# A change to a kernel

A Trainium2 kernel in raw Bass. Each change is traced through the code before it is run; then its result is given, and at the end why.

## The inputs

From the reference program:

~~~python
D_MODEL = 1024
BATCH = 1
SEQ = 256
DEPTH = 2
REL_BUCKETS = 32
REL_MAX_EXACT = 16
REL_MAX_DIST = 128
ATTN_HEADS = 8
GLA_HEADS = 4
GLA_DK = 64
GLA_DV = 128
GLA_RANK = 16
GLA_TAU = 16.0
GLA_CHUNK = 64
SWA_HEADS = ATTN_HEADS
SWA_KV_HEADS = 2
SWA_DH = 64
SWA_WINDOW = 128
MOBA_HEADS = ATTN_HEADS
MOBA_KV_HEADS = 2
MOBA_DH = 128
MOBA_BLOCK = 256
MOBA_TOPK = 3
MOBA_Q_CHUNK = 32
EPS = 1e-6
A_WIDTH = GLA_HEADS * GLA_DV
B_WIDTH = SWA_HEADS * SWA_DH
C_WIDTH = MOBA_HEADS * MOBA_DH
EVEN_WIDTH = A_WIDTH + B_WIDTH
EVEN_SPLITS = (GLA_HEADS * GLA_DK, GLA_HEADS * GLA_DK, A_WIDTH, GLA_RANK, A_WIDTH,
               B_WIDTH, SWA_KV_HEADS * SWA_DH, SWA_KV_HEADS * SWA_DH, B_WIDTH)
EVEN_COLS = 2832
ODD_SPLITS = (C_WIDTH, MOBA_KV_HEADS * MOBA_DH, MOBA_KV_HEADS * MOBA_DH, C_WIDTH)
ODD_COLS = 2560
N_EVEN = (DEPTH + 1) // 2
N_ODD = DEPTH // 2
PLE_DIM = 256
N_EVEN_2 = (DEPTH + 1) // 2
N_ODD_2 = DEPTH // 2
DA_HEADS = 4
DA_HEAD_DIM = 64
ROPE_THETA = 500000.0
def setup_inputs(seed=0):
    out = dict(first_inputs(seed))
    for name, value in second_inputs(seed + 1).items():
        if name != "x":
            out[name + "_2"] = value
    for name, value in third_inputs(seed + 2).items():
        if name != "x":
            out[name + "_3"] = value
    return out
def setup_inputs(seed=0):
    import zlib
    import numpy as np
    out = dict(_drawn_inputs(seed))
    spreads = {}
    factors = {'c_ln_b_2': 2.748,
     'attn_norm_g_3': 2.7,
     'mla_q_norm_g_3': 8.0,
     'mla_kv_norm_g_3': 8.0,
     'ffn_norm_g_3': 4.087,
     'final_norm_g_3': 2.979}
    for name, (base, spread) in spreads.items():
        noise = np.random.default_rng([zlib.crc32(name.encode()), seed]).standard_normal(out[name].shape)
        drawn = base * np.exp(spread * noise) if base else spread * noise
        out[name] = jnp.asarray(drawn.astype(out[name].dtype))
    for name, factor in factors.items():
        out[name] = (out[name] * factor).astype(out[name].dtype)
    return out
~~~

## The kernel

This version passes the check below. Parts that the changes do not touch are left out, as marked.

~~~python
import concourse.bass as bass
from concourse import mybir
F32 = mybir.dt.float32
F32R = mybir.dt.float32r
I32 = mybir.dt.int32
U32 = mybir.dt.uint32
ALU = mybir.AluOpType
ACT = mybir.ActivationFunctionType
AX_X = mybir.AxisListType.X
ENG = mybir.EngineType
ds = bass.ds
P = 128
D = 1024
KT = D // P
SEQ = 256
NT = SEQ // P
META = 16
KEYS3 = META + SEQ
CHUNK = 2048
CW = CHUNK // KT
# ... lines 21 to 23 left out
FF = 2816
FG = FF // (2 * P)
NEXP = 8
# ... lines 27 to 37 left out
SUMMED = (NEXP - 2, NEXP - 1)
MOE_PRODUCTS = 2 + 2 * (NEXP - 1) + 4
# ... lines 40 to 45 left out
    at, table = 0, {}
# ... lines 47 to 60 left out
class Prog:
    def __init__(self, e, step):
        self.e, self.own = e, step
        self.sent, self.passed = {}, {}
# ... lines 65 to 67 left out
        other.sent, other.passed = dict(self.sent), dict(self.passed)
        other.chunk, other.again = self.chunk, AHEAD + MOE_CHUNKS
        return other
    def tell(self, ins, sem):
        ins.then_inc(sem, 1)
        self.sent[sem.num] = self.sent.get(sem.num, 0) + 1
    def told(self, sem):
        return sem, self.sent[sem.num]
    def next(self, sem, by=1):
        self.passed[sem.num] = self.passed.get(sem.num, 0) + by
        return sem, self.passed[sem.num]
    def step(self, ins):
        self.tell(ins, self.own)
    def join(self):
        self.e.wait_ge(*self.told(self.own))
def last_layer(X):
    return 1 + NEXP + (NEXP if X.again else 0)
class Flow:
    def __init__(self, nc, name):
# ... lines 87 to 89 left out
        self.high_made, self.split, self.used = sem("high_made"), sem("split"), sem("used")
        self.silu, self.acted, self.act_turned = sem("silu"), sem("acted"), sem("act_turned")
        self.act_high, self.act_low = sem("act_high"), sem("act_low")
        self.chosen, self.product, self.part_high, self.part_low = (
            sem("chosen"), sem("product_made"), sem("part_high"), sem("part_low"))
# ... lines 95 to 114 left out
        self.high = buf("high", [P, RING, CHUNK], F32R)
        self.low = buf("low", [P, RING, CHUNK], F32R)
# ... lines 117 to 121 left out
        self.xT = (buf("xT_high", [P, KT, KEYS3], F32R), buf("xT_low", [P, KT, KEYS3], F32R))
# ... lines 123 to 133 left out
        self.ps = nc.alloc_psum_tensor("ps", [P, 8, 512], F32)
# ... lines 135 to 140 left out
        self.main = Flow(nc, "chunk")
# ... lines 142 to 145 left out
        at, width = CONSTS[name]
# ... lines 147 to 150 left out
        at, width = COLS[name]
        return self.cols[:, at:at + width]
    def row(self, name):
        at, width = ROWS[name]
# ... lines 155 to 172 left out
        for half in range(2):
# ... lines 174 to 190 left out
def split_high(A, k, flow, c, i=0, halves=(0, 1)):
    slot = c % RING
    for half in halves:
        cols = slice(half * HALF, (half + 1) * HALF)
        A.e.wait_ge(flow.landed[slot][half], i * 16 + (c // RING + 1) * 16)
        if half == 0 and (type(i) is not int or c >= RING):
            A.e.wait_ge(flow.used, i * RING + (c + 1 - RING))
        A.e.copy(k.high[:, slot, cols], k.ring[:, slot, cols]).then_inc(flow.high_made, 1)
def split_low(V, k, flow, c, i=0, halves=(0, 1)):
    slot = c % RING
    for half in halves:
# ... lines 202 to 205 left out
def wait_split(T, flow, c, i=0):
    T.e.wait_ge(flow.split, i * (2 * RING) + (2 * c + 2))
def weights(k, c, lo, n):
    slot = c % RING
    return k.high[:, slot, lo:lo + n], k.low[:, slot, lo:lo + n]
def times(T, out, x, w, start, stop, **more):
# ... lines 212 to 217 stand in the diff
def split_low_next(V, k, c, halves=(0, 1)):
    if c < k.n_chunks + V.again:
# ... lines 220 to 223 left out
def turn_pe(T, k, src, tiles, k_tiles, freed="parts_low", at=0):
# ... lines 225 to 229 left out
        for n, kt in enumerate(ks):
# ... lines 231 to 239 left out
        at = 8 * ("first", "third").index(gain) + kt
        return k.both_gains[:, at:at + 1]
    return 1.0 if gain is None else k.col(gain, kt)
def turn_act(A, k, tiles, k_tiles, high, gain=None, at=0, k0=0):
# ... lines 244 to 246 left out
        for n, kt in enumerate(ks):
# ... lines 248 to 251 left out
def turn_dve(V, k, tiles, k_tiles, dst, gain=None, at=0, k0=0):
    width = sum(tiles)
    high, low = dst
    for b, ks in enumerate(turn_banks(tiles, k_tiles)):
        V.e.wait_ge(*V.next(k.s["parts_high"]))
        for n, kt in enumerate(ks):
# ... lines 258 to 261 left out
def parts_made(T, k):
    T.e.wait_ge(k.s["parts_low"], T.passed[k.s["parts_low"].num])
def preload(A, k, func):
    A.e.activation(k.small[0:1, 218:219], k.small[0:1, 216:217], func)
def newton(V, k, out, var, scratch, done=None):
# ... lines 267 to 286 left out
def banks_free(T, sem):
    T.e.wait_ge(sem, T.passed[sem.num])
def turn_columns(T, k, b, t):
    for n in range(2):
        kt = 2 * b + n
        ins = T.e.transpose(k.ps[:, 4 + b, (n * NT + t) * P:(n * NT + t + 1) * P], k.h[:, t, kt * P:(kt + 1) * P],
                            k.const("ident"))
    return ins
def turn_pair(T, k, b, turned="turned"):
    turn_columns(T, k, b, 0)
    T.tell(turn_columns(T, k, b, 1), k.s[turned])
def turn_first(T, k, turned="turned"):
    turn_pair(T, k, 0, turned)
    turn_pair(T, k, 1, turned)
def turn_last(T, k, t, turned="turned"):
    for b in (2, 3):
        ins = turn_columns(T, k, b, t)
        if t == NT - 1:
            T.tell(ins, k.s[turned])
def turn_first_dve(V, k, gain):
    turn_dve(V, k, TWO, 4, k.xT, gain, at=4)
def turn_last_dve(V, k, gain):
    turn_dve(V, k, TWO, 4, tuple(part[:, 4:8, :] for part in k.xT), gain, at=6, k0=4)
def first_products(T, k, sem, bank):
# ... lines 311 to 321 stand in the diff
        turn_last(T, k, 0)
        turn_last(T, k, 1)
    else:
# ... lines 325 to 341 stand in the diff
    T.chunk += 1
def first_pairs_pe(T, k, tiles):
    c = T.chunk
# ... lines 345 to 360 stand in the diff
            x = (high[:, kt, SEQ:KEYS3], low[:, kt, SEQ:KEYS3])
            ins = times(T, k.ps[0:META, 2, 0:CW], x, weights(k, c, kt * CW, CW), kt == 0, kt == KT - 1)
    T.tell(ins, k.main.used)
# ... lines 364 to 367 left out
        ins = A.e.activation(k.work[:, SCR + t * 512:SCR + (t + 1) * 512], k.h[:, t, cols], ACT.Square,
                             accum_out=squares_of(k, 0)[:, 2 * half + t:2 * half + t + 1])
# ... lines 370 to 382 left out
def deferred_act(A, k, gain, sem, first, last, twice=False, start=False):
    turn_act(A, k, TWO, 4, k.xT[0], gain, at=4)
    if start:
        split_high(A, k, k.main, A.chunk)
    A.e.wait_ge(sem, A.passed.get(sem.num, 0) + first)
# ... lines 388 to 414 left out
def scale_twice_dve(V, k, ahead=None):
# ... lines 416 to 418 left out
        ins = V.e.tensor_tensor(gained[:, t, :], k.h[:, t, :], k.wide[:, 0, :], ALU.mult)
# ... lines 420 to 434 left out
    V.e.wait_ge(*V.told(k.s["gained"]))
# ... lines 436 to 438 left out
    at = WIDE_ROWS.index(name)
# ... lines 440 to 461 left out
    for kt in range(KT):
        ins = T.e.transpose(k.ps[:, 7, kt * META:(kt + 1) * META], meta_of(k)[:, kt * P:(kt + 1) * P],
                            k.const("ident", META)[:, 0:META])
    T.tell(ins, k.s["meta_turned"])
def meta_parts_dve(V, k):
    scaled_rows = k.work[:, 6144 + D:6144 + D + KT * META].rearrange("p (k m) -> p k m", k=KT)
    high, low = (part[:, :, SEQ:KEYS3] for part in k.xT)
# ... lines 469 to 478 left out
    def __init__(self, k, c0, u0, n, i=0):
        par = n % 2
        self.n, self.i, self.e, self.first, self.last = n, i, n // FG, n % FG == 0, n % FG == FG - 1
        self.up = (c0 + 3 * n - 1 if n else c0, c0 + 3 * n if n else c0 + 1)
# ... lines 483 to 485 left out
        self.bank, self.turned = k.ps[:, 4 + par, :], k.ps[:, 6 + par, 0:2 * P]
        self.act = k.area(SWI, 2, 2 * P)[:, par, :]
        self.silu = k.area(SWI + 512, 2, 2 * P)[:, par, :]
        self.parts = tuple(part[:, 2 * P * par:2 * P * (par + 1)] for part in k.smallT)
# ... lines 490 to 504 left out
def dense_pe(T, k, u):
    high, low = k.xT
    flow, c0 = k.main, T.chunk
    acts = hidden_of(k)[2]
    sem, parts = k.s["added"], k.s["parts_low"]
    def products(f, c, m, kts):
        for kt in kts:
            ins = times(T, k.ps[:, 4 + f, m * SEQ:(m + 1) * SEQ], weights(k, c, kt * CW + m * P, P),
# ... lines 513 to 532 stand in the diff
        for m in range(2):
            ins = products(f, c, m, range(KT))
        ins.then_inc(flow.used, 1)
    def sums(f, t, half, c, start=False, stop=False):
        return times(T, k.ps[:, 2 * t + half, :], tuple(part[:, f, t * P:(t + 1) * P] for part in acts),
# ... lines 538 to 544 left out
    def turn_round(i, start=False):
# ... lines 546 to 549 left out
        down(1, c0 + 3, i, start).then_inc(flow.used, 1)
# ... lines 551 to 557 left out
        ins = T.e.matmul(k.ps[:, 6, t * P:(t + 1) * P], k.const("tril")[:, P - 1:P].to_broadcast([P, P]),
                         scale_rows(k)[1][:, t, :], start=True, stop=True)
    T.tell(ins, k.s["scale_spread"])
    products(1, c0 + 1, 1, range(KT)).then_inc(flow.used, 1)
# ... lines 562 to 571 left out
    down(1, c - 1, i, False).then_inc(flow.used, 1)
# ... lines 573 to 578 left out
        T.tell(sums(1, t, 0, c, stop=True), k.s["ffn_made"])
    sums(0, 0, 1, c)
    T.tell(sums(1, 0, 1, c, stop=True), k.s["ffn_made"])
# ... lines 582 to 586 left out
    sums(1, 1, 1, c, stop=True).then_inc(flow.used, 1)
    T.chunk += FFN_CHUNKS
    T.next(k.s["ffn_added"], 2)
def skip_split(A, k, flow, c, i=0):
    if type(i) is not int or c < k.n_chunks + A.again:
        split_high(A, k, flow, c, i)
def skip_split_low(V, k, flow, c, i=0):
    if type(i) is not int or c < k.n_chunks + V.again:
        split_low(V, k, flow, c, i)
def dense_act(A, k, u):
    flow, c0 = k.main, A.chunk
    places, sums, (high, low) = hidden_of(k)
# ... lines 599 to 601 left out
    def parts(f, i, last=False):
# ... lines 603 to 605 left out
        else:
            A.e.wait_ge(flow.used, i * RING + (c0 + 1 + last))
        A.e.copy(high[:, f, :], places[:, f, :]).then_inc(flow.act_high, 1)
# ... lines 609 to 625 left out
def dense_dve(V, k, u):
    flow, c0 = k.main, V.chunk
    places, sums, (high, low) = hidden_of(k)
    spread, diagonal = scale_rows(k)
    def scale(f, i, c):
        V.e.wait_ge(flow.used, i * RING + c + 1)
# ... lines 632 to 635 left out
    def parts(f, i):
        V.e.wait_ge(flow.act_high, i * 2 + (units_signalled(u) + f + 1))
        V.e.tensor_tensor(low[:, f, :], places[:, f, :], high[:, f, :].bitcast(F32), ALU.subtract).then_inc(
            flow.act_low, 1)
    V.e.wait_ge(*V.told(k.s["scaled"]))
    for t in range(NT):
        ins = V.e.tensor_scalar(diagonal[:, t, :], k.const("ident"), scale_of(k)[:, t:t + 1], None, ALU.mult)
# ... lines 643 to 666 left out
def dense_out_dve(V, k, t, half):
    if t and half:
        V.e.wait_ge(k.main.used, V.chunk)
# ... lines 670 to 674 left out
def heads_made(T, k):
    for name in ("heads_v", "heads_a"):
        if T.passed.get(k.s[name].num):
            T.e.wait_ge(k.s[name], T.passed[k.s[name].num])
# ... lines 679 to 686 left out
def attended(T, k):
    T.e.wait_ge(k.s["outed"], T.passed[k.s["outed"].num])
# ... lines 689 to 734 left out
class Steps:
# ... lines 736 to 741 left out
        self.at, self.all = (0, keys[0]), sum(keys)
# ... lines 743 to 762 left out
    def got(self, k, h):
        bank, at = self.outs[h % 2]
        return k.ps[:, bank, at:at + NT * self.dv]
def step_pe(T, k, a, s):
# ... lines 767 to 794 left out
    if 0 <= h < a.heads:
        bank, at = a.prob[h % 2]
# ... lines 797 to 818 left out
        ins = A.e.activation(L, L, ACT.Exp, bias=nmax[:, s, t:t + 1], accum_out=total[:, s, t:t + 1])
    A.tell(ins, k.s["soft"])
def spread_act(A, k, a, s):
# ... lines 822 to 824 left out
    bank, at = a.prob[h % 2]
# ... lines 826 to 828 left out
    ins = A.e.copy(k.probT[:, h % 2, 0:3, :].rearrange("p b w -> p (b w)"), k.ps[:, bank, at:at + 3 * P])
    if a.meta:
        ins = A.e.copy(k.probM[0:META, h % 2, :, :].rearrange("p b w -> p (b w)"), a.meta_rows(k))
# ... lines 832 to 834 left out
def mask_dve(V, k, a, s):
# ... lines 836 to 843 left out
    V.e.wait_ge(*V.told(k.s["masked_l"]))
# ... lines 845 to 847 left out
        ins = V.e.tensor_reduce(nmax[:, s, t:t + 1], a.row_of(k, s, t), AX_X, ALU.max, negate=True)
# ... lines 849 to 862 left out
        ins = V.e.tensor_tensor(a.out(h), got, total[:, h, :].unsqueeze(2).to_broadcast([P, NT, a.dv]), ALU.mult)
# ... lines 864 to 876 left out
def set_up_sync(k):
# ... lines 878 to 887 left out
        for half in range(2):
# ... lines 889 to 891 left out
    sp.dma_start(e.up, a["gla_up"]).then_inc(s["params"], 16)
# ... lines 893 to 919 left out
        ins = T.e.matmul(k.ps[0:8, 6 + kind, 0:BIAS], k.small[0:33, 192:200], bucket[:, kind, 0:BIAS],
                         start=True, stop=True)
# ... lines 922 to 942 left out
def chunk_pe(T, k, m, tiles, after=None, within=None, bank=None):
    c = T.chunk
    high, low = k.xT
# ... lines 946 to 950 left out
    for t, rows in enumerate(tiles):
        out = k.ps[0:rows, m % 2 if bank is None else bank, t * CW:(t + 1) * CW] if t < NT else k.ps[0:rows, 2, 0:CW]
        if t == NT and m:
            T.e.wait_ge(k.s["evac"], T.passed[k.s["evac"].num] + 1)
        for kt in range(KT):
# ... lines 956 to 964 left out
def evac_act(A, k, dst, m, func=None, at=None, r=None, bank=None):
    A.e.wait_ge(k.main.used, A.chunk + 1)
    got = k.ps[:, m % 2 if bank is None else bank, :].rearrange("p (t w) -> p t w", t=NT)
    at = m * CW if at is None else at
    if r is None:
        ins = A.e.activation(dst[:, :, at:at + CW], got, func or ACT.Copy)
    else:
        for t in range(NT):
# ... lines 973 to 989 stand in the diff
            T.chunk += 1
    if n == 7 and part == 1:
        T.next(k.s["added"], 3)
def half_dve(V, k, n):
# ... lines 994 to 996 left out
    else:
# ... lines 998 to 1008 stand in the diff
    else:
        turn_first(T, k)
        T.next(k.s["parts_low"], 2)
    for part in range(2):
        half_pe(T, k, 7, part)
# ... lines 1014 to 1051 left out
        self.up, self.downT = k.work[0:16, 4608:4864], k.work[0:16, 4864:5120]
# ... lines 1053 to 1087 left out
    for kt in range(KT):
        w = tuple(part[:, kt, :] for part in g.down_parts)
        ins = times(T, k.ps[0:16, 2, 0:SEQ], w, (k.xT[0][:, kt, 0:SEQ], k.xT[1][:, kt, 0:SEQ]), kt == 0, kt == KT - 1)
# ... lines 1091 to 1094 left out
        ins = T.e.matmul(k.ps[:, 3, t * 256:(t + 1) * 256], g.downT[:, t * P:(t + 1) * P], g.up, start=True, stop=True)
# ... lines 1096 to 1101 left out
        for pair in range(2):
# ... lines 1103 to 1135 left out
def even_pe(T, k):
# ... lines 1137 to 1169 left out
    def after10(t):
        if t == 0:
            T.e.wait_ge(*T.next(k.s["copied"]))
            T.e.wait_ge(k.s["evac"], T.passed[k.s["evac"].num] + 1)
# ... lines 1174 to 1180 left out
    jobs.pe(T, k, range(2, 3))
    T.e.wait_ge(*T.next(k.s["gla_done"]))
# ... lines 1183 to 1191 stand in the diff
    half_pe(T, k, 3, 0)
# ... lines 1193 to 1199 stand in the diff
    a, r = g.swa(k), scale_of(k)
    split_high_next(A, k, 2)
    scaled(A, k)
    evac_act(A, k, g.pr, 0, r=r)
# ... lines 1204 to 1210 left out
    A.step(A.e.activation(g.t1, g.t1, ACT.Exp, scale=-1.0))
    A.join()
    A.tell(A.e.activation(g.t1, g.t1, ACT.Ln, bias=1.0), s["logged"])
    evac_act(A, k, g.pr, 1, r=r)
# ... lines 1215 to 1217 left out
    evac_act(A, k, g.pr, 2, r=r)
# ... lines 1219 to 1221 left out
    A.e.activation(g.t2, g.b, ACT.Exp, scale=-1.0)
# ... lines 1223 to 1226 left out
    evac_act(A, k, g.pr, 3, r=r)
# ... lines 1228 to 1230 left out
    evac_act(A, k, g.pr, 4, ACT.Silu, r=r)
    split_high_next(A, k, 7)
    evac_act(A, k, g.pr, 5, ACT.Silu, r=r)
    split_high_next(A, k, 8)
    evac_act(A, k, g.pr, 6, ACT.Silu, r=r)
    A.e.wait_ge(*A.next(s["gla_made"]))
    for b in range(2):
        ins = A.e.copy(k.mix[:, :, 0:512].rearrange("p t (h u e) -> p t h u e", h=2, u=2)[:, :, :, b, :],
                       k.ps[:, 4 + b, :].rearrange("p (h t e) -> p t h e", h=2, t=NT))
    A.tell(ins, s["copied"])
    split_high_next(A, k, 9)
    evac_act(A, k, g.pr, 7, ACT.Silu, r=r)
# ... lines 1243 to 1245 left out
    evac_act(A, k, g.pr, 8, r=r)
    split_high_next(A, k, 11)
    evac_act(A, k, g.pr, 9, r=r)
    jobs_act(A, k, g.swa_jobs, SWA_BANKS, range(2))
    split_high_next(A, k, 12)
    evac_act(A, k, g.pr, 10, r=r)
    jobs_act(A, k, g.swa_jobs, SWA_BANKS, range(2, 3))
    turn_act(A, k, TWO, 4, k.xT[0], at=1)
# ... lines 1254 to 1266 left out
def even_dve(V, k):
    g, ps, s = Even(k), k.ps, k.s
# ... lines 1269 to 1274 left out
        ins = V.e.scalar_tensor_tensor(g.t2[:, t, :], g.z[:, t, :], scale_of(k)[:, t:t + 1], g.b_up, ALU.mult, ALU.add)
# ... lines 1276 to 1296 left out
    V.e.wait_ge(*V.told(s["cleared"]))
    mask = k.const("tri").bitcast(U32).unsqueeze(1).to_broadcast([P, NT, P])
    for h in range(4):
        ins = V.e.copy_predicated(g.attT[:, h], mask, g.out(k, h).rearrange("p (t c) -> p t c", t=NT))
# ... lines 1301 to 1305 left out
        for pair in range(2):
# ... lines 1307 to 1359 left out
def odd_pe(T, k):
# ... lines 1361 to 1387 left out
    T.e.wait_ge(k.s["outed"], T.passed[k.s["outed"].num] + 1)
# ... lines 1389 to 1397 stand in the diff
    step_pe(T, k, a, 8)
    half_pe(T, k, 2, 0)
    half_pe(T, k, 2, 1)
    step_pe(T, k, a, 9)
    half_pe(T, k, 3, 0)
# ... lines 1403 to 1409 stand in the diff
    a = o.steps(k)
# ... lines 1411 to 1618 left out
def mixer_pe(T, k):
# ... lines 1620 to 1635 left out
    T.e.wait_ge(k.s["evac"], T.passed[k.s["evac"].num] + 1)
# ... lines 1637 to 1643 left out
    chunk_pe(T, k, 11, TWO)
    T.e.wait_ge(*T.next(k.s["mixed"]))
# ... lines 1646 to 1657 stand in the diff
    zT, bT, cT = conv_of(k)
    c0, r = A.chunk, scale_of(k)
# ... lines 1660 to 1690 left out
def mixer_dve(V, k):
# ... lines 1692 to 1718 left out
    V.e.wait_ge(*V.told(k.s["outed"]))
# ... lines 1720 to 1763 left out
def ple_gate_pe(T, k, m):
    c = T.chunk
    high, low = k.xT
# ... lines 1767 to 1773 left out
def ple_last_gate_pe(T, k):
    c = T.chunk
    high, low = k.xT
# ... lines 1777 to 1799 left out
def ple_pe(T, k, sem):
    p_tm, pT, gate, tmp = ple_of(k)
    T.tell(first_products(T, k, sem, 0), k.main.used)
# ... lines 1803 to 1813 left out
def ple_act(A, k, gain, twice=False):
    p_tm, pT, gate, tmp = ple_of(k)
    c0 = A.chunk
    def sigmoid(m):
        A.e.wait_ge(k.main.used, A.chunk + 1)
# ... lines 1819 to 1823 left out
    def pair(b):
# ... lines 1825 to 1840 left out
    added = A.passed.get(k.s["prod_out"].num, 0)
    A.e.wait_ge(k.s["prod_out"], added + 2)
# ... lines 1843 to 1854 left out
def ple_dve(V, k, gain):
# ... lines 1856 to 1858 left out
    def out(n):
# ... lines 1860 to 1863 left out
        else:
            V.e.wait_ge(k.main.used, c0 + 3)
# ... lines 1866 to 1869 left out
    def pair(b):
        V.e.wait_ge(*V.next(k.s["parts_high"]))
# ... lines 1872 to 1896 left out
def spatial_pe(T, k):
# ... lines 1898 to 1913 left out
            meta_pe(T, k)
# ... lines 1915 to 1928 stand in the diff
    mu, var, r = k.small[:, 0:2], k.small[:, 4:6], k.small[:, 8:10]
    c0 = A.chunk
    def evac(n):
        evac_act(A, k, z, n, ACT.Gelu, (n + 4) % 8 * CW, scale_of(k))
# ... lines 1933 to 1946 left out
    A.e.wait_ge(*A.told(k.s["evac"]))
# ... lines 1948 to 1966 left out
def spatial_dve(V, k):
# ... lines 1968 to 1980 left out
    V.e.wait_ge(*V.told(k.s["centred"]))
# ... lines 1982 to 1997 left out
    def groups(pair):
        V.e.wait_ge(*V.next(k.s["gated_mm"]))
        V.e.wait_ge(k.s["evac"], evac + 5 + pair)
# ... lines 2001 to 2044 left out
def router_operand_act(A, k, half):
    xs = Route(k).xs
    A.e.wait_ge(k.s["heads_turned"], A.next(k.s["heads_turned"], 2)[1] - 1)
# ... lines 2048 to 2052 left out
def router_operand_dve(V, k, half):
    xs = Route(k).xs
    V.e.wait_ge(*V.next(k.s["heads_turned"], 2))
# ... lines 2056 to 2060 left out
def route_pe(T, k):
    r, ps, s = Route(k), k.ps, k.s
    def scores(kts):
        for t in range(NT):
            for kt in kts:
                ins = T.e.matmul(ps[:, 3, t * 8:(t + 1) * 8], r.xs[:, kt, t * P:(t + 1) * P], r.rw[:, kt, :],
                                 start=(t == 0 and kt == 0), stop=(kt == KT - 1), skip_group_check=True)
# ... lines 2068 to 2079 stand in the diff
    T.e.wait_ge(*T.next(s["chosen_made"]))
    T.e.matmul(ps[:, 0, 0:16], k.const("upto"), r.chosen.rearrange("p t e -> p (t e)"), start=True, stop=True)
    T.tell(T.e.matmul(ps[:, 0, 8:16], r.ones, r.chosen[:, 0, :], start=False, stop=True, skip_group_check=True),
           s["counted"])
    T.e.matmul(ps[:, 1, 0:8], r.ones, r.chosen[:, 0, :], start=True, stop=False)
    T.tell(T.e.matmul(ps[:, 1, 0:8], r.ones, r.chosen[:, 1, :], start=False, stop=True), s["counted"])
    T.e.wait_ge(*T.next(s["normed"]))
def route_act(A, k):
# ... lines 2088 to 2090 left out
    A.e.wait_ge(s["added"], A.passed[s["added"].num] + 6)
    A.step(square_act(A, k, 0))
    preload(A, k, ACT.Sqrt)
    router_operand_act(A, k, 1)
    A.e.wait_ge(*A.next(s["added"], 8))
# ... lines 2096 to 2106 stand in the diff
    r, ps, s, sm = Route(k), k.ps, k.s, k.small
    experts = k.const("experts")
    V.e.memset(r.ones, 1.0)
    V.step(V.e.memset(r.place, 0.0))
# ... lines 2111 to 2132 left out
    V.tell(V.e.tensor_tensor(d, d, scale_of(k), ALU.mult), s["diff"])
    V.e.wait_ge(*V.next(s["counted"]))
# ... lines 2135 to 2143 stand in the diff
                                            r.place[:, t, 0:NEXP], ALU.is_equal, ALU.mult))
    V.join()
# ... lines 2146 to 2166 left out
    for t in range(NT):
        V.step(V.e.tensor_scalar(r.gates[:, t, :], experts, r.idf[:, t, 0:1], rr[:, t:t + 1], ALU.is_equal, ALU.mult))
        V.step(V.e.tensor_scalar(r.pick[:, t, :], experts, r.idf[:, t, 1:2], e1[:, t:t + 1], ALU.is_equal, ALU.mult))
        V.join()
        V.step(V.e.tensor_tensor(r.gates[:, t, :], r.gates[:, t, :], r.pick[:, t, :], ALU.add))
# ... lines 2172 to 2178 stand in the diff
        self.sel, self.spread = k.area(1024, NT, P), k.spread
        self.weighted = k.area(4096, NEXP * NT, P)
        self.chosen = self.weighted
# ... lines 2182 to 2191 left out
def slot_tokens(k, u):
    return tuple(part[:, :, u * SLOTS:(u + 1) * SLOTS] for part in k.xT)
def by_half(rows, half):
    return rows[:, 4 * half:4 * half + 4, :]
def out_parts(k, e, half):
    return tuple(by_half(part, half) for part in slot_tokens(k, e % 2))
# ... lines 2198 to 2203 left out
def moe_pe(T, k, flow, c0, u0, read=None):
# ... lines 2205 to 2225 left out
    def up(g, j, turned=None):
        c = g.up[j]
        wait_split(T, flow, c, g.i)
        x = slot_tokens(k, g.e % 2)
        for n in range(KT // 2):
            if n == 2 and turned is not None:
                turn(turned)
# ... lines 2233 to 2238 stand in the diff
            ins = T.e.transpose(g.turned[:, f * P:(f + 1) * P], g.act[:, f * P:(f + 1) * P], ident)
        ins.then_inc(flow.act_turned, 1)
    def down(g, c, i, last=False):
# ... lines 2242 to 2246 left out
        for f, half in order:
            ins = times(T, ps[:, 2 * (g.e % 2) + half, :], tuple(part[:, f * P:(f + 1) * P] for part in g.parts),
                        weights(k, c, f * D + half * 512, 512), g.first and f == 0, g.last and f == 1,
                        skip_group_check=True)
            if last and (f, half) == (1, 0):
                T.tell(ins, flow.half_down)
        ins.then_inc(flow.used, 1)
# ... lines 2254 to 2266 left out
    def one(g):
        before = Round(k, c0, u0, g.n - 1, g.i)
        if g.first:
            T.e.wait_ge(*T.next(flow.part_low, 2))
# ... lines 2271 to 2280 left out
    else:
        T.e.wait_ge(*T.next(flow.chosen))
        gather(2, 0)
        gather(3, 1)
    more = None
    if read is not None:
        T.e.wait_ge(*T.next(k.s["routed"]))
# ... lines 2288 to 2307 stand in the diff
def moe_act(A, k, flow, c0, u0, read=None):
    m, ps, more = Moe(k), k.ps, None
    def high(u, bank, n):
        A.e.wait_ge(*A.next(flow.product))
# ... lines 2312 to 2315 left out
    def gates(n):
        A.e.wait_ge(*A.next(flow.w_turned))
        if n > SUMMED[0]:
            A.e.wait_ge(*A.told(flow.gates_made))
# ... lines 2320 to 2324 left out
    def silu(g):
        A.e.wait_ge(flow.used, g.i * RING + (g.up[1] + 1))
        A.e.activation(g.silu, g.hidden[:, 0, :], ACT.Silu).then_inc(flow.silu, 1)
    def parts(g):
        A.e.wait_ge(flow.act_turned, g.count())
        A.e.copy(g.parts[0], g.turned).then_inc(flow.act_high, 1)
    def keep(e, n):
        A.e.wait_ge(flow.used, c0 + 3 * n + 2)
        A.tell(A.e.copy(m.out(e), ps[:, 2 * (e % 2):2 * (e % 2) + 2, :].rearrange("p b w -> p (b w)")), flow.kept)
    def beside(e, r):
# ... lines 2335 to 2339 left out
        if e == NEXP - 1 and r == NEXP + 2:
            A.e.wait_ge(*A.told(flow.gates_made))
# ... lines 2342 to 2360 left out
    if read is not None:
        A.e.wait_ge(*A.next(k.s["routed"]))
        more = read()
# ... lines 2364 to 2371 left out
    A.e.wait_ge(flow.used, c0 + MOE_CHUNKS)
    rows(SUMMED[1], out_sums(k, SUMMED[1]), 1)
    return more
def moe_dve(V, k, flow, c0, u0, gates, place, read=None):
    m, ps, more = Moe(k), k.ps, None
# ... lines 2377 to 2384 left out
    def low(u, bank, n):
        V.e.wait_ge(*V.next(flow.part_high))
# ... lines 2387 to 2391 left out
    def rows(e, src):
        for half in range(2):
            high, low_part = out_parts(k, e, half)
            V.e.wait_ge(*V.next(flow.part_high))
# ... lines 2396 to 2425 left out
    def parts(g):
        V.e.wait_ge(flow.act_high, g.count())
        V.e.tensor_tensor(g.parts[1], g.turned, g.parts[0].bitcast(F32), ALU.subtract).then_inc(flow.act_low, 1)
# ... lines 2429 to 2459 left out
    if read is not None:
        V.e.wait_ge(*V.told(k.s["routed"]))
        more = read()
# ... lines 2463 to 2520 left out
def block2_pe(T, k):
# ... lines 2522 to 2526 left out
    more = moe_pe(T, k, k.main, T.chunk, 1, lambda: overflow(k, ENG.PE))
    T.chunk += MOE_CHUNKS
    return more
def block2_act(A, k):
# ... lines 2531 to 2539 left out
    more = moe_act(A, k, k.main, A.chunk, 1, lambda: overflow(k, ENG.Activation))
    A.chunk += MOE_CHUNKS
    return more
def block2_dve(V, k):
# ... lines 2544 to 2558 left out
    more = moe_dve(V, k, k.main, V.chunk, 1, r.gates, r.place, lambda: overflow(k, ENG.DVE))
# ... lines 2560 to 2617 left out
def evac3_act(A, k, b3, m, mat=None, width=CW):
    A.e.wait_ge(k.main.used, A.chunk + 1)
# ... lines 2620 to 2644 left out
def index_dve(V, k, b3, heads):
    for h in heads:
        V.e.wait_ge(*V.next(k.s["relu_made"]))
        if h:
            V.e.wait_ge(*V.told(k.s["idx_added"]))
# ... lines 2650 to 2659 left out
def choose_dve(V, k, b3, s):
    at = (0, b3.keys[0])
    if s == 0:
        V.join()
        V.e.wait_ge(*V.told(k.s["idx_added"]))
# ... lines 2665 to 2685 left out
def small_norm_act(A, k, b3):
    ss, r = k.small[:, 12:17], k.small[:, 20:25]
    preload(A, k, ACT.Sqrt)
    A.e.wait_ge(*A.told(k.s["evac"]))
# ... lines 2690 to 2710 left out
def ukv_pe(T, k, b3):
# ... lines 2712 to 2718 left out
    T.e.wait_ge(k.s["evac"], T.passed[k.s["evac"].num] + 2)
    for n in range(2):
        x = tuple(part[:, 0, 2 * P:KEYS3] for part in b3.ckvT)
        ins = times(T, meta_kv(k, n), x, weights(k, c, n * 512, 512), True, True)
    T.tell(ins, k.main.used)
    T.chunk += 1
def meta_kv(k, n):
    return k.ps[0:META, (7, 2)[n], :]
# ... lines 2727 to 2738 stand in the diff
        T.next(k.s["small_out"], 3)
def between_pe(T, k, b3, mla, dsa):
    c, evac = T.chunk, k.s["evac"]
    high, low = k.xT
    def products(t, rows, kts):
        out = k.ps[0:rows, 1, t * CW:(t + 1) * CW] if t < NT else k.ps[0:rows, 2, 0:CW]
        for kt in kts:
            x = (high[:, kt, t * P:t * P + rows], low[:, kt, t * P:t * P + rows])
            ins = times(T, out, x, weights(k, c, kt * CW, CW), kt == 0, kt == KT - 1)
        return ins
# ... lines 2749 to 2754 left out
    T.e.wait_ge(k.s["masked_l"], T.passed[k.s["masked_l"].num] + len(mla.score))
# ... lines 2756 to 2770 left out
def block3_pe(T, k):
# ... lines 2772 to 2784 left out
    T.e.wait_ge(*T.next(k.s["index_roped"]))
# ... lines 2786 to 2792 stand in the diff
    for rows, src in ((META, b3.meta_rows[:, 160:224]), (P, b3.pr[:, 0, 160:224]), (P, b3.pr[:, 1, 160:224])):
# ... lines 2794 to 2801 left out
    def after5(t):
# ... lines 2803 to 2805 left out
        if t == 1:
            T.e.wait_ge(*T.next(k.s["mla_roped"]))
            T.e.wait_ge(k.s["small_out"], T.passed[k.s["small_out"].num])
            mla_jobs.pe(T, k, range(6))
        if t == 2:
            mla_jobs.pe(T, k, range(6, 12))
            T.e.wait_ge(k.s["relu_made"], T.passed[k.s["relu_made"].num])
# ... lines 2813 to 2824 left out
    chunk_pe(T, k, 6, TWO, after6)
# ... lines 2826 to 2843 stand in the diff
    b3 = Third(k)
# ... lines 2845 to 2866 left out
    A.e.wait_ge(k.main.used, A.chunk + 1)
# ... lines 2868 to 2921 left out
    A.e.wait_ge(k.main.used, A.chunk + 1)
# ... lines 2923 to 3026 left out
def gathers_pool(G, k, turn):
    m, flow, r, first = Moe(k), k.main, Route(k), 1 - turn
    product = turn * MOE_PRODUCTS
# ... lines 3030 to 3070 left out
def experts_pool(G, k):
    scatter_pool(G, k)
    G.e.wait_ge(*G.next(k.s["routed"]))
    more = overflow(k, ENG.Pool)
# ... lines 3075 to 3108 left out
def tensor_program(k):
    T = Prog(k.nc.tensor, None)
    block1_pe(T, k)
    more = block2_pe(T, k)
# ... lines 3113 to 3120 left out
def scalar_program(k):
# ... lines 3122 to 3124 left out
    more = block2_act(A, k)
# ... lines 3126 to 3133 left out
def vector_program(k):
# ... lines 3135 to 3137 left out
    more = block2_dve(V, k)
# ... lines 3139 to 3154 left out
def sync_program(k):
# ... lines 3156 to 3159 left out
    more = overflow(k, ENG.SP)
# ... lines 3161 to 3217 left out
def weight_stream(w):
# ... lines 3219 to 3229 left out
    def swiglu(w1, w3, w2):
        e = w1.shape[0]
        up = np.empty((e, FF // P, P, KT, 2, P), w1.dtype)
        up[:, :, :, :, 0] = w1.reshape(e, KT, P, FF // P, P).transpose(0, 3, 2, 1, 4)
        up[:, :, :, :, 1] = w3.reshape(e, KT, P, FF // P, P).transpose(0, 3, 2, 1, 4)
        up = up.reshape(e * FG, 2, P, CHUNK)
        down = w2.reshape(e * FG, 2, P, D).transpose(0, 2, 1, 3).reshape(e * FG, P, CHUNK)
        up, down = up.reshape(e, FG, 2, P, CHUNK), down.reshape(e, FG, P, CHUNK)
# ... lines 3238 to 3244 left out
    def experts(w1, w3, w2):
        n = NEXP * FG
        up = np.empty((NEXP, FG, 2, P, KT // 2, 2, 2 * P), w1.dtype)
        for m, a in enumerate((w1, w3)):
            up[..., m, :] = a.reshape(NEXP, 2, KT // 2, P, FG, 2 * P).transpose(0, 4, 1, 3, 2, 5)
        up = up.reshape(n, 2, P, CHUNK)
# ... lines 3251 to 3272 left out
    parts = [
# ... lines 3274 to 3283 left out
def small_arrays(w):
# ... lines 3285 to 3302 left out
    up, b_up = w["gla_w_up"][0], w["gla_b_up"][0][None]
# ... lines 3304 to 3313 left out
def host_arrays(inputs):
    import numpy as np
    w = {name: np.asarray(a) for name, a in inputs.items()}
    parts = weight_stream(w)
# ... lines 3318 to 3332 left out
~~~

## The check

Each version is built for the chip and then run in the instruction-level simulator with its race detector on. The run must end, and the outputs must be finite and agree with the reference within bounds. A version can fail by a data race, a semaphore race, a deadlock, NaN or inf, wrong values, a read of memory that it has not written, or a refusal by the build. The simulator fills memory that was never written with NaN and refuses most reads of bytes that still belong to an earlier tile.

## Change 1, to the kernel above

~~~diff
--- before.py
+++ after.py
@@ -212,6 +212,15 @@
     T.e.matmul(out, x[0], w[0], start=start, stop=False, **more)
     T.e.matmul(out, x[0], w[1], start=False, stop=False, **more)
     return T.e.matmul(out, x[1], w[0], start=False, stop=stop, **more)
+def high_times(T, out, x, w, start, **more):
+    T.e.matmul(out, x[0], w[0], start=start, stop=False, **more)
+    T.e.matmul(out, x[0], w[1], start=False, stop=False, **more)
+def low_times(T, out, x, w, stop, **more):
+    return T.e.matmul(out, x[1], w[0], start=False, stop=stop, **more)
+def wait_high(T, k, short=0):
+    T.e.wait_ge(k.s["parts_high"], T.passed[k.s["parts_low"].num] - short)
+def wait_low(T, k, short=0):
+    T.e.wait_ge(k.s["parts_low"], T.passed[k.s["parts_low"].num] - short)
 def split_high_next(A, k, c, halves=(0, 1)):
     if c < k.n_chunks + A.again:
         split_high(A, k, k.main, c, 0, halves)
@@ -311,11 +320,15 @@
     c = T.chunk
     high, low = k.xT
     parts = k.s["parts_low"]
-    def products(t, kts):
+    def terms(t, kt):
+        x = (high[:, kt, t * P:(t + 1) * P], low[:, kt, t * P:(t + 1) * P])
+        return T, k.ps[:, bank, t * CW:(t + 1) * CW], x, weights(k, c, kt * CW, CW)
+    def high_products(t, kts):
         for kt in kts:
-            x = (high[:, kt, t * P:(t + 1) * P], low[:, kt, t * P:(t + 1) * P])
-            ins = times(T, k.ps[:, bank, t * CW:(t + 1) * CW], x, weights(k, c, kt * CW, CW), t == 0 and kt == 0,
-                        kt == KT - 1, skip_group_check=True)
+            high_times(*terms(t, kt), t == 0 and kt == 0, skip_group_check=True)
+    def low_products(t, kts):
+        for kt in kts:
+            ins = low_times(*terms(t, kt), kt == KT - 1, skip_group_check=True)
         return ins
     if sem is None:
         T.e.wait_ge(k.s["x_last"], 16)
@@ -325,17 +338,26 @@
         T.e.wait_ge(sem, T.passed[sem.num] - 1)
         turn_last(T, k, 0)
     T.e.wait_ge(k.main.split, 2 * c + 1)
-    T.e.wait_ge(parts, T.passed[parts.num])
-    products(0, range(4))
+    wait_high(T, k, 1)
+    high_products(0, range(2))
+    wait_high(T, k)
+    high_products(0, range(2, 4))
+    wait_low(T, k)
+    low_products(0, range(4))
     if sem is not None:
         T.e.wait_ge(sem, T.passed[sem.num])
         turn_last(T, k, 1)
-    products(1, range(4))
+    high_products(1, range(4))
+    low_products(1, range(4))
     wait_split(T, k.main, c)
     for b in range(2):
-        T.e.wait_ge(*T.next(parts))
+        T.next(parts)
+        wait_high(T, k)
         for t in range(NT):
-            ins = products(t, range(4 + 2 * b, 6 + 2 * b))
+            high_products(t, range(4 + 2 * b, 6 + 2 * b))
+        wait_low(T, k)
+        for t in range(NT):
+            ins = low_products(t, range(4 + 2 * b, 6 + 2 * b))
     return ins
 def first_chunk_pe(T, k):
     T.tell(first_products(T, k, k.s["added"], 0), k.main.used)
@@ -345,16 +367,22 @@
     high, low = k.xT
     wait_split(T, k.main, c)
     T.e.wait_ge(k.s["evac"], T.next(k.s["evac"], N_OUT)[1] - 1)
+    def terms(t, kt):
+        x = (high[:, kt, t * P:(t + 1) * P], low[:, kt, t * P:(t + 1) * P])
+        return T, k.ps[:, 0, t * CW:(t + 1) * CW], x, weights(k, c, kt * CW, CW)
     for b in range(4):
-        T.e.wait_ge(*T.next(k.s["parts_low"]))
+        T.next(k.s["parts_low"])
+        wait_high(T, k)
         for t in range(NT):
             if (b, t) == (1, 1):
                 T.e.wait_ge(*T.next(k.s["prod_out"]))
                 turn_pair(T, k, 3)
             for kt in (2 * b, 2 * b + 1):
-                x = (high[:, kt, t * P:(t + 1) * P], low[:, kt, t * P:(t + 1) * P])
-                ins = times(T, k.ps[:, 0, t * CW:(t + 1) * CW], x, weights(k, c, kt * CW, CW), t == 0 and kt == 0,
-                            kt == KT - 1, skip_group_check=True)
+                high_times(*terms(t, kt), t == 0 and kt == 0, skip_group_check=True)
+        wait_low(T, k)
+        for t in range(NT):
+            for kt in (2 * b, 2 * b + 1):
+                ins = low_times(*terms(t, kt), kt == KT - 1, skip_group_check=True)
     if len(tiles) > NT:
         T.e.wait_ge(*T.next(k.s["meta_parts"]))
         for kt in range(KT):
@@ -513,20 +541,38 @@
                         (high[:, kt, 0:SEQ], low[:, kt, 0:SEQ]), m == 0 and kt == 0, kt == KT - 1,
                         skip_group_check=True)
         return ins
+    def high_products(m, kts):
+        for kt in kts:
+            out, w = k.ps[:, 4, m * SEQ:(m + 1) * SEQ], weights(k, c0, kt * CW + m * P, P)
+            T.e.matmul(out, w[0], high[:, kt, 0:SEQ], start=(m == 0 and kt == 0), stop=False, skip_group_check=True)
+            T.e.matmul(out, w[1], high[:, kt, 0:SEQ], start=False, stop=False, skip_group_check=True)
+    def low_products(m, kts):
+        for kt in kts:
+            out, w = k.ps[:, 4, m * SEQ:(m + 1) * SEQ], weights(k, c0, kt * CW + m * P, P)
+            ins = T.e.matmul(out, w[0], low[:, kt, 0:SEQ], start=False, stop=(kt == KT - 1), skip_group_check=True)
+        return ins
     def first():
         T.e.wait_ge(flow.split, 2 * c0 + 1)
         T.e.wait_ge(sem, T.passed[sem.num] - 1)
         turn_last(T, k, 0)
-        T.e.wait_ge(parts, T.passed[parts.num])
-        products(0, c0, 0, range(4))
+        wait_high(T, k, 1)
+        high_products(0, range(2))
+        wait_high(T, k)
+        high_products(0, range(2, 4))
+        wait_low(T, k)
+        low_products(0, range(4))
         T.e.wait_ge(sem, T.passed[sem.num])
         turn_last(T, k, 1)
         products(0, c0, 1, range(4))
         wait_split(T, flow, c0)
         for b in range(2):
-            T.e.wait_ge(*T.next(parts))
+            T.next(parts)
+            wait_high(T, k)
             for m in range(2):
-                ins = products(0, c0, m, range(4 + 2 * b, 6 + 2 * b))
+                high_products(m, range(4 + 2 * b, 6 + 2 * b))
+            wait_low(T, k)
+            for m in range(2):
+                ins = low_products(m, range(4 + 2 * b, 6 + 2 * b))
         ins.then_inc(flow.used, 1)
     def up(f, c, i=0):
         wait_split(T, flow, c, i)
@@ -973,17 +1019,27 @@
             ins = A.e.activation(dst[:, t, at:at + CW], got[:, t, :], func or ACT.Copy, scale=r[:, t:t + 1])
     A.tell(ins, k.s["evac"])
     A.chunk += 1
-def half_pe(T, k, n, part):
+def half_pe(T, k, n, part, fresh=False):
     c, t, bank = T.chunk, n % NT, n % 3
     high, low = k.xT
     if part == 0:
         wait_split(T, k.main, c)
         if n >= 3:
             T.e.wait_ge(*T.next(k.s["added"]))
-    for kt in range(2 * part, 2 * part + 2):
+    def terms(kt):
         at = 4 * (n // 4) + kt
-        x = tuple(half[:, at, t * P:(t + 1) * P] for half in k.xT)
-        ins = times(T, k.ps[:, bank, :], x, weights(k, c, kt * 512, 512), kt == 0, kt == 3)
+        return T, k.ps[:, bank, :], tuple(half[:, at, t * P:(t + 1) * P] for half in k.xT), weights(k, c, kt * 512, 512)
+    pair = range(2 * part, 2 * part + 2)
+    if fresh:
+        wait_high(T, k, 1 - part)
+        for kt in pair:
+            high_times(*terms(kt), kt == 0)
+        wait_low(T, k, 1 - part)
+        for kt in pair:
+            ins = low_times(*terms(kt), kt == 3)
+    else:
+        for kt in pair:
+            ins = times(*terms(kt), kt == 0, kt == 3)
     if part == 1:
         T.tell(ins, k.s["half_made"] if t == 0 else k.main.used)
         if t == NT - 1:
@@ -998,11 +1054,11 @@
         V.e.wait_ge(k.main.used, V.chunk + 1)
         V.chunk += 1
     V.tell(V.e.tensor_tensor(k.h[:, t, cols], k.h[:, t, cols], k.ps[:, n % 3, :], ALU.add), k.s["added"])
-def last_halves_pe(T, k, router=False):
+def last_halves_pe(T, k, router=False, fresh=True):
     added = k.s["added"]
     for n in (4, 5, 6):
         for part in range(2):
-            half_pe(T, k, n, part)
+            half_pe(T, k, n, part, fresh and n == 4)
     T.e.wait_ge(added, T.passed[added.num] + 2)
     if router:
         turn_first(T, k, "heads_turned")
@@ -1183,9 +1239,8 @@
     turn_pe(T, k, k.mix_tile, TWO, 4, at=1)
     step_pe(T, k, a, 1)
     heads_made(T, k)
-    parts_made(T, k)
     for n in range(6):
-        half_pe(T, k, n // 2, n % 2)
+        half_pe(T, k, n // 2, n % 2, n < 2)
         step_pe(T, k, a, 2 + n)
     step_pe(T, k, a, 8)
     step_pe(T, k, a, 9)
@@ -1193,7 +1248,6 @@
     attended(T, k)
     turn_pe(T, k, lambda t, rows: k.mix[:, t, 512:1024], TWO, 4, at=5)
     half_pe(T, k, 3, 1)
-    parts_made(T, k)
     last_halves_pe(T, k)
 def even_act(A, k):
     g, s = Even(k), k.s
@@ -1389,9 +1443,8 @@
     turn_pe(T, k, k.mix_tile, TWO, 4)
     heads_made(T, k)
     step_pe(T, k, a, 6)
-    parts_made(T, k)
-    half_pe(T, k, 0, 0)
-    half_pe(T, k, 0, 1)
+    half_pe(T, k, 0, 0, True)
+    half_pe(T, k, 0, 1, True)
     step_pe(T, k, a, 7)
     half_pe(T, k, 1, 0)
     half_pe(T, k, 1, 1)
@@ -1403,7 +1456,6 @@
     attended(T, k)
     turn_pe(T, k, lambda t, rows: k.mix[:, t, 512:1024], TWO, 4, at=3)
     half_pe(T, k, 3, 1)
-    parts_made(T, k)
     last_halves_pe(T, k)
 def odd_act(A, k):
     o = Odd(k)
@@ -1646,12 +1698,11 @@
     turn_pe(T, k, k.mix_tile, TWO, 4, at=5)
     T.e.wait_ge(*T.next(k.s["evac"], 2))
     plain_pe(T, k, m.gate, 3)
-    parts_made(T, k)
     for n in range(4):
         for part in range(2):
-            half_pe(T, k, n, part)
+            half_pe(T, k, n, part, n == 0)
     T.e.wait_ge(*T.next(k.s["conv_low"]))
-    last_halves_pe(T, k)
+    last_halves_pe(T, k, fresh=False)
 def mixer_act(A, k):
     m = Mixer(k)
     a = m.steps(k)
@@ -1915,14 +1966,12 @@
     chunk_pe(T, k, 7, TWO, after7)
     groups(range(4, 8))
     T.e.wait_ge(*T.next(k.s["evac"], 2))
-    parts_made(T, k)
     for n in range(4):
         for part in range(2):
-            half_pe(T, k, n, part)
+            half_pe(T, k, n, part, n == 0)
         if n == 1:
             T.e.wait_ge(*T.next(k.s["spatial_done"], 2))
             turn_pe(T, k, lambda t, rows: k.mix[:, t, 512:1024], TWO, 4, at=4)
-    parts_made(T, k)
     last_halves_pe(T, k, router=True)
 def spatial_act(A, k):
     z, wsT, scr, normed_v = spatial_of(k)
@@ -2068,12 +2117,12 @@
         return ins
     T.e.wait_ge(s["added"], T.passed[s["added"].num] - 1)
     turn_last(T, k, 0, "heads_turned")
+    T.e.wait_ge(s["added"], T.passed[s["added"].num])
+    turn_last(T, k, 1, "heads_turned")
     T.e.wait_ge(*T.next(s["router_loaded"], 16))
     T.e.wait_ge(*T.next(s["xs_act"]))
     T.e.wait_ge(*T.next(s["xs_dve"]))
     scores(range(4))
-    T.e.wait_ge(s["added"], T.passed[s["added"].num])
-    turn_last(T, k, 1, "heads_turned")
     T.e.wait_ge(*T.next(s["xs_act"]))
     T.e.wait_ge(*T.next(s["xs_dve"]))
     T.tell(scores(range(4, 8)), s["route_made"])
@@ -2096,11 +2145,11 @@
     A.join()
     A.tell(square_act(A, k, 1), s["squared"])
     root_act(A, k, scale_of(k))
-    preload(A, k, ACT.Exp)
     scaled(A, k)
     for t in range(NT):
         ins = A.e.activation(k.mix[:, t, :], k.h[:, t, :], ACT.Copy, scale=scale_of(k)[:, t:t + 1])
     A.tell(ins, s["normed"])
+    preload(A, k, ACT.Exp)
     A.e.wait_ge(*A.next(s["diff"]))
     A.tell(A.e.activation(k.small[:, 212:214], k.small[:, 210:212], ACT.Exp), s["expd"])
 def route_dve(V, k):
@@ -2135,9 +2184,10 @@
     V.step(V.e.tensor_tensor(r.place[:, :, 0:8], ps[:, 0, 0:16].rearrange("p (t e) -> p t e", t=NT), r.chosen,
                              ALU.mult))
     V.join()
+    choose_first(V, k, r.place)
+    V.e.wait_ge(*V.told(k.main.chosen))
     V.step(V.e.tensor_scalar(r.place, r.place, 1.0, None, ALU.subtract))
     V.join()
-    choose_first(V, k, r.place)
     for rank in range(2):
         for t in range(NT):
             V.step(V.e.scalar_tensor_tensor(r.hot[:, NT * rank + t, :], experts, r.idf[:, t, rank:rank + 1],
@@ -2172,7 +2222,7 @@
 def choose_first(V, k, place):
     m = Moe(k)
     for t in range(NT):
-        ins = V.e.tensor_scalar(m.sel[:, t, :], m.slots, place[:, t, 0:1], None, ALU.is_equal)
+        ins = V.e.tensor_scalar(m.sel[:, t, :], m.slots, 1.0, place[:, t, 0:1], ALU.add, ALU.is_equal)
     V.tell(ins, k.main.chosen)
 class Moe:
     def __init__(self, k):
@@ -2233,6 +2283,19 @@
             kt = j * (KT // 2) + n
             ins = times(T, g.bank, (x[0][:, kt, :], x[1][:, kt, :]), weights(k, c, n * 512, 512), kt == 0, kt == KT - 1)
         ins.then_inc(flow.used, 1)
+    def first_up(g, j, made):
+        c = g.up[j]
+        x = slot_tokens(k, g.e % 2)
+        def terms(n):
+            kt = j * (KT // 2) + n
+            return T, g.bank, (x[0][:, kt, :], x[1][:, kt, :]), weights(k, c, n * 512, 512)
+        wait_split(T, flow, c, g.i)
+        for n in range(KT // 2):
+            high_times(*terms(n), j == 0 and n == 0)
+        T.e.wait_ge(flow.part_low, made)
+        for n in range(KT // 2):
+            ins = low_times(*terms(n), j == 1 and n == KT // 2 - 1)
+        ins.then_inc(flow.used, 1)
     def turn(g):
         T.e.wait_ge(flow.acted, g.count())
         for f in range(2):
@@ -2288,20 +2351,23 @@
         more = read()
     start = Round(k, c0, u0, 0)
     for j in range(2):
-        T.e.wait_ge(*T.next(flow.part_low))
-        up(start, j)
+        made = T.next(flow.part_low)[1]
+        T.e.wait_ge(flow.part_high, made)
+        first_up(start, j, made)
     expert_rounds(k, c0, u0, ENG.PE, one, lambda e: (e == 0 and not T.again) or e == NEXP - 1)
     T.e.wait_ge(*T.next(flow.spread_made, 2))
     turn(Round(k, c0, u0, NEXP * FG - 1))
     for e in SUMMED:
         for half in range(2):
-            T.e.wait_ge(*T.next(flow.part_low))
-            for t in range(NT):
-                for n, part in enumerate(out_parts(k, e, half)):
+            made = T.next(flow.part_low)[1]
+            for n, part in enumerate(out_parts(k, e, half)):
+                T.e.wait_ge((flow.part_high, flow.part_low)[n], made)
+                for t in range(NT):
                     ins = T.e.matmul(token_sums(k, half, t), m.spread[:, e, t * P:(t + 1) * P], part,
-                                     start=(e == SUMMED[0] and n == 0), stop=(e == SUMMED[1] and n == 1))
-                if e == SUMMED[1]:
-                    T.tell(ins, flow.product)
+                                     start=(e == SUMMED[0] and n == 0), stop=(e == SUMMED[1] and n == 1),
+                                     skip_group_check=True)
+                    if e == SUMMED[1] and n == 1:
+                        T.tell(ins, flow.product)
         if e == SUMMED[0]:
             down(Round(k, c0, u0, NEXP * FG - 1), c0 + MOE_CHUNKS - 1, 0, last=True)
     return more
@@ -2727,12 +2793,22 @@
 def uq_pe(T, k, b3, part):
     c = T.chunk
     wait_split(T, k.main, c)
+    def terms(n, t, kt):
+        x = tuple(part[:, kt, t * P:(t + 1) * P] for part in b3.cqT)
+        return T, k.ps[:, 3 + n, t * CW:(t + 1) * CW], x, weights(k, c, kt * 768 + n * CW, CW)
     for n in part:
+        if n == 0:
+            wait_high(T, k)
+            for t in range(NT):
+                for kt in range(2):
+                    high_times(*terms(n, t, kt), t == 0 and kt == 0, skip_group_check=True)
+            wait_low(T, k)
         for t in range(NT):
             for kt in range(2):
-                x = tuple(part[:, kt, t * P:(t + 1) * P] for part in b3.cqT)
-                ins = times(T, k.ps[:, 3 + n, t * CW:(t + 1) * CW], x, weights(k, c, kt * 768 + n * CW, CW), kt == 0,
-                            kt == 1)
+                if n == 0:
+                    ins = low_times(*terms(n, t, kt), kt == 1, skip_group_check=True)
+                else:
+                    ins = times(*terms(n, t, kt), kt == 0, kt == 1)
         T.tell(ins, k.main.used if n == 2 else k.s["small_made"])
     if 2 in part:
         T.chunk += 1
@@ -2786,7 +2862,6 @@
     T.e.wait_ge(*T.next(k.s["pool_roped"]))
     index = Jobs(T, k, b3.index_jobs, INDEX_JOB_BANKS)
     index.pe(T, k, range(2))
-    parts_made(T, k)
     uq_pe(T, k, b3, range(1))
     heads_made(T, k)
     at = 0
@@ -2826,18 +2901,16 @@
     chunk_pe(T, k, 7, TWO, lambda t: step_pe(T, k, mla, 2 + t))
     chunk_pe(T, k, 8, THREE, lambda t: step_pe(T, k, mla, 4 + t))
     between_pe(T, k, b3, mla, dsa)
-    parts_made(T, k)
     for n in range(4):
         for part in range(2):
             if (n, part) == (2, 0):
                 banks_free(T, k.s["evac"])
             if (n, part) != (3, 1):
-                half_pe(T, k, n, part)
+                half_pe(T, k, n, part, n == 0)
             step_pe(T, k, dsa, 2 + 2 * n + part)
     attended(T, k)
     turn_pe(T, k, lambda t, rows: k.mix[:, t, 512:1024], TWO, 4, at=3)
     half_pe(T, k, 3, 1)
-    parts_made(T, k)
     last_halves_pe(T, k)
     dense_pe(T, k, last_layer(T))
 def block3_act(A, k):
~~~

### Trace

1. The hunks, in order.
- `times` area: adds `high_times` (two terms using x[0]), `low_times` (the x[1] term), `wait_high` on `parts_high`, and `wait_low` on `parts_low`. Both waits use `T.passed[parts_low]`.
- `first_products`: splits the terms. Output is `ps[:, bank]`, and the printed callers give bank 0.
- `first_pairs_pe`: the same, in bank 0.
- `dense_pe.first`: the same, with output `ps[:, 4, m*SEQ:(m+1)*SEQ]`.
- `half_pe` gains `fresh`. Its banks are n % 3.
- `last_halves_pe`: `fresh` on n == 4.
- even, odd, mixer, spatial and block3: `parts_made` removed, `fresh` passed.
- `route_pe`: `turn_last(1)` moved earlier. `route_act`: the Exp preload moved.
- `route_dve` and `choose_first`: comparison moved before the subtraction of 1.
- `moe_pe`: `first_up`, and the token sums reordered.
- `uq_pe`: n == 0 split, in bank 3.

2. Do the `parts_high` counts match the `parts_low` counts? `turn_dve` does `V.e.wait_ge(*V.next(k.s["parts_high"]))` once for each bank. The old PE code counted one `parts_low` for each bank, for example the two `T.next(parts)` in `first_products`. With N passed after `turn_first`, N-1 means the first pair and N the second, on either semaphore. The printed counts agree.

3. Does the split keep the accumulation right in `first_products`? t = 0, kt = 0 carries start, which clears the bank's bits. t = 1 starts with False on clear bits and overwrites. The low terms come after every high term of their tile pair, and kt = 7 carries stop on the low term. The sum is the same three products. `first_pairs_pe` runs the same way: b = 0 starts, b = 3 stops, and (1, 1) still turns pair 3 before its high terms.

4. What does `parts_high` prove about PSUM? ScalarE writes the high part from the turned bank. VectorE then waits on `parts_high` and forms the low part from the same bank and the high part. The PSUM reading line lies among the omitted lines 258-261, but `high, low = dst` supplies only destinations and no argument brings in an SBUF copy of the turned values. The remainder therefore has to come from the turned PSUM bank. So `parts_high` at N-1 shows ScalarE finished with the first bank, while VectorE's read of it is only then allowed to begin. Of the two, only `parts_low` frees the bank.

5. Which banks are turned for the first pairs? `turn_columns` writes `k.ps[:, 4 + b, ...]`. `turn_pair(T, k, 0)` gives bank 4 and pair 1 gives bank 5. `turn_first_dve` uses `at=4`, so the bank is at + b. `turn_last` gives banks 6 and 7, matched by `at=6`.

6. `first_products` with bank 0: bank 0 is not among 4 to 7, so writing after `wait_high` overlaps no low-part read. `first_pairs_pe` also writes bank 0. Closed by the `0` in the output expression of `first_pairs_pe` and in the printed calls of `first_products`.

7. `dense_pe.first`: does its output meet a turned bank? The new `high_products` has `out = k.ps[:, 4, m * SEQ:(m + 1) * SEQ]`. For m = 0 this is columns 0 to 255 of bank 4. Pair 0, n = 0, t = 0 and 1 was turned into columns 0 to 255 of bank 4, and n = 1 into 256 to 511. The addresses coincide.

8. Order on PE in `first()`: split wait, `added` at passed-1, `turn_last(0)`, `wait_high(T, k, 1)`, then `high_products(0, range(2))`, whose first matmul has start=True on bank 4. `wait_low(T, k)` comes after all eight high matmuls of range(4). In the old code `T.e.wait_ge(parts, T.passed[parts.num])` stood before the first product, so both low parts had finished reading banks 4 and 5.

9. Could the `added` wait cover it? `half_pe` at n == 7 adds 3 to the passed count, after the wait for +2 that precedes `turn_first`. Passed-1 is therefore the add of half 6, and passed is the add of half 7. PE issues half 6 before `turn_first`. VectorE would need to place `turn_first_dve` ahead of the add of half 6, which would make that ready add wait for the turning. The VectorE lines are left out. The old separate wait on `parts` after the same `added` wait suggests no such cover. The wait for half 7 stands later than the writes. The split wait names chunk c0's first half and says nothing of the turned parts in any printed line.

10. The consequence in bank 4: VectorE starts pair 0's low part once `parts_high` reaches N-1, and PE is released by that same value. Both touch bank 4, all quadrants, the same columns. The Trainium skill's PSUM page says TensorE writing a bank and quadrant while VectorE reads it is a collision, and that the hardware does not arbitrate. It is also a plain write against a pending read.

11. `half_pe` in `odd_pe`: `turn_pe(T, k, k.mix_tile, TWO, 4)` has at = 0, so banks 0 and 1 by the rule of step 5. `half_pe(T, k, 0, 0, True)` writes bank 0 % 3 = 0 after `wait_high(T, k, 1)`, with `wait_low` behind the high terms. `step_pe(T, k, a, 6)` stands between, and its waits are left out. This looks like the same hazard a second time. In the even block at = 1 gives banks 1 and 2 while half 0 uses bank 0, and half 1, in bank 1, follows `wait_low` with short 0. The mixer's at = 5 is clear of bank 0.

12. `last_halves_pe`, n = 4 uses bank 1. Turned banks there are 3, 4 (at=3), 5, 6 (at=5) or 4, 5 (at=4). No overlap. Mixer passes `fresh=False` and keeps its `conv_low` wait.

13. `choose_first`: slots + 1 == place equals slots == place - 1 on small integers. `V.e.wait_ge(*V.told(k.main.chosen))` keeps the in-place subtraction behind both reads. Moving the Exp preload after the copies alters no value.

14. Token sums: `out_parts` gives four rows of SLOTS columns for half of D, consistent with one 512-column output for each (half, t). Whether the two t outputs sit in separate banks is in an omitted line. `first_up` writes `g.bank` = bank 4, while the two printed gathers carry 2 and 3. `uq_pe` n = 0 starts once in bank 3, and t = 1 follows on clear bits.

15. Weighing: the strongest finding is bank 4 in `dense_pe.first`, released by the same increment that starts VectorE's read of it, with `wait_low` too late. Odd bank 0 repeats the pattern. Arithmetic and counts otherwise hold, and no cycle of waits appears. The forecast is an unordered access in PSUM reported by the race detector. The remaining doubt is the omitted VectorE order.

Verdict before the run: it fails with a data race (chance of passing: 14 in 100).

### Result

The version failed with a data race.

~~~text
PsumBankConflict: PSUM bank conflict (core 0): PE WRITE(ps) and the earlier DVE READ(ps) both use PSUM bank 0, partitions 0-31, and nothing orders them: the earlier instruction is DVE instruction #224 and engine PE is only synchronized with DVE instructions through #222.
Prior Instruction I-18079 : DVE TensorScalarPtr out=[dt.float32r@xT_low_set+272:[[2176, 128], [1, 256]]] in=[dt.float32@ps_set+256:[[4096, 128], [1, 256]], 1, dt.float32@xT_high_set+272:[[2176, 128], [1, 256]]] op0=AluOpType.mult reverse0=False op1=AluOpType.subtract reverse1=False apply_transpose=False is_tensor_scalar_addr=False is_scalar_tensor_tensor=True is_tensor_tensor_scan=False negate_second_output=False  update:S[parts_low]++1
Current Instruction I-1603 :  PE Matmult wait:S[parts_high]>=13 out=[dt.float32@ps_set:[[4096, 128], [1, 512]]] in=[dt.float32r@high_set+2048:[[6144, 128], [1, 512]], dt.float32r@xT_high_set:[[2176, 128], [1, 128]]] start_tensor_calc=True stop_tensor_calc=False tile_size=(128, 128) tile_position=(0, 0) 
~~~

## Why change 1 failed

Another version passed the same check. Against the failing version:

~~~diff
--- before.py
+++ after.py
@@ -555,12 +555,12 @@
         T.e.wait_ge(flow.split, 2 * c0 + 1)
         T.e.wait_ge(sem, T.passed[sem.num] - 1)
         turn_last(T, k, 0)
-        wait_high(T, k, 1)
-        high_products(0, range(2))
+        wait_low(T, k, 1)
+        products(0, c0, 0, range(2))
         wait_high(T, k)
         high_products(0, range(2, 4))
         wait_low(T, k)
-        low_products(0, range(4))
+        low_products(0, range(2, 4))
         T.e.wait_ge(sem, T.passed[sem.num])
         turn_last(T, k, 1)
         products(0, c0, 1, range(4))
@@ -1443,8 +1443,9 @@
     turn_pe(T, k, k.mix_tile, TWO, 4)
     heads_made(T, k)
     step_pe(T, k, a, 6)
-    half_pe(T, k, 0, 0, True)
-    half_pe(T, k, 0, 1, True)
+    parts_made(T, k)
+    half_pe(T, k, 0, 0)
+    half_pe(T, k, 0, 1)
     step_pe(T, k, a, 7)
     half_pe(T, k, 1, 0)
     half_pe(T, k, 1, 1)
@@ -2901,12 +2902,13 @@
     chunk_pe(T, k, 7, TWO, lambda t: step_pe(T, k, mla, 2 + t))
     chunk_pe(T, k, 8, THREE, lambda t: step_pe(T, k, mla, 4 + t))
     between_pe(T, k, b3, mla, dsa)
+    parts_made(T, k)
     for n in range(4):
         for part in range(2):
             if (n, part) == (2, 0):
                 banks_free(T, k.s["evac"])
             if (n, part) != (3, 1):
-                half_pe(T, k, n, part, n == 0)
+                half_pe(T, k, n, part)
             step_pe(T, k, dsa, 2 + 2 * n + part)
     attended(T, k)
     turn_pe(T, k, lambda t, rows: k.mix[:, t, 512:1024], TWO, 4, at=3)
~~~

The refused instruction is a `start_tensor_calc=True` matmul over 512 columns of PSUM bank 0, with `xT_high_set` at offset 0. That shape fits `half_pe` at n = 0, part 0, with `fresh` true. The site is likely `odd_pe`, where `turn_pe(T, k, k.mix_tile, TWO, 4)` has at = 0 and so turns into banks 0 and 1. The message does not name the block, and `block3_pe` makes the same kind of call.

`wait_high(T, k, 1 - part)` lets PE through at `parts_high` >= 13, which shows the high copy made. `turn_dve` starts on `parts_high` too. VectorE instruction #224 still reads `ps_set+256`, 256 columns of bank 0, to form the low part, and raises `parts_low` only at its end. PE knows VectorE only through #222.

In the starting kernel `parts_made(T, k)` held PE for `parts_low`. The repair restores it in `odd_pe` and `block3_pe`. In `dense_pe` it puts `wait_low(T, k, 1)` before the first write to bank 4. These waits are a cure.

The deciding rule is in the message and on the Trainium skill's PSUM page: PE and VectorE must be ordered per bank and quadrant. The skill states that an overlap raises `PSUM_COLLISION` and gives wrong reads. Here the matmul also overwrites columns 256 to 511, so a chip would be harmed when the two overlap.

The trace in hindsight. The forecast was right. Step 4 decided it: `parts_high` only starts VectorE's read of the turned bank. Step 11 then named bank 0 in `odd_pe`, the pair that fits the message.

Step 15 ranked another place first, "the strongest finding is bank 4 in `dense_pe.first`". The reported conflict is in bank 0. The bank 4 fault was not run to a report, and the passing version does not have it.

Step 4 inferred the PSUM read from left-out lines. The message settles it with a read at `ps_set+256`. The doubt of step 11 about `step_pe(T, k, a, 6)` is settled if the site is `odd_pe`. Step 9's order of the VectorE adds stays unshown. `block3_pe`, which the repair also changes, was not examined for this hazard.

To carry over. When a wait for the low part is loosened to one for the high part, compare the bank of the first matmul with the banks of the turned data. If they meet, the bank is free only once PE knows the last reader complete, even though the matmul's operands are ready.
